# A change to a kernel

A Trainium2 kernel in raw Bass. Each change is traced through the code before it is run; then its result is given, and at the end why.

## The inputs

From the reference program:

~~~python
D_MODEL = 2048
BATCH = 1
SEQ = 512
DEPTH = 2
D_INNER_A = D_MODEL
SSD_HEAD_DIM = 64
SSD_HEADS = D_INNER_A // SSD_HEAD_DIM
SSD_GROUPS = 4
SSD_STATE = 128
SSD_CHUNK = 128
CONV_WIDTH = 4
CONV_DIM = D_INNER_A + 2 * SSD_GROUPS * SSD_STATE
D_INNER_B = D_MODEL
SGU_CHUNK = 128
SGU_GROUP_DIM = 128
SGU_GROUPS = D_INNER_B // SGU_GROUP_DIM
D_INNER_C = D_MODEL
SB_HEAD_DIM = 128
SB_HEADS = D_INNER_C // SB_HEAD_DIM
SB_BLOCK = 128
EVEN_IN = 2 * D_INNER_A + 2 * SSD_GROUPS * SSD_STATE + SSD_HEADS + 3 * D_INNER_B
ODD_IN = 4 * D_INNER_C
N_EVEN = (DEPTH + 1) // 2
N_ODD = DEPTH // 2
NORM_EPS = 1e-5
kernel_name = "hybrid_ssd_sgu_stickbreak_trunk"
_drawn_inputs = setup_inputs
def setup_inputs(seed: int = 0) -> dict:
    key = jax.random.key(seed)
    ks = jax.random.split(key, 20)
    f32 = jnp.float32
    nrm = lambda k, shp, sc: jax.random.normal(k, shp, f32) * sc
    dt = jnp.exp(jax.random.uniform(ks[5], (N_EVEN, SSD_HEADS), f32)
                 * (math.log(0.1) - math.log(0.001)) + math.log(0.001))
    return {
        "x": jax.random.normal(ks[0], (BATCH, SEQ, D_MODEL), f32),
        "norm_w": 1.0 + nrm(ks[1], (DEPTH, D_MODEL), 0.05),
        "final_norm_w": 1.0 + nrm(ks[2], (D_MODEL,), 0.05),
        "ev_w_in": nrm(ks[3], (N_EVEN, D_MODEL, EVEN_IN), D_MODEL ** -0.5),
        "ev_conv_w": nrm(ks[4], (N_EVEN, CONV_WIDTH, CONV_DIM), CONV_WIDTH ** -0.5),
        "ev_conv_b": nrm(ks[6], (N_EVEN, CONV_DIM), 0.02),
        "ev_dt_bias": dt + jnp.log(-jnp.expm1(-dt)),
        "ev_a_log": jnp.log(jax.random.uniform(ks[7], (N_EVEN, SSD_HEADS), f32, 1.0, 16.0)),
        "ev_d_skip": 1.0 + nrm(ks[8], (N_EVEN, SSD_HEADS), 0.1),
        "ev_ssd_norm_w": 1.0 + nrm(ks[9], (N_EVEN, D_INNER_A), 0.05),
        "ev_sgu_ln_w": 1.0 + nrm(ks[10], (N_EVEN, D_INNER_B), 0.05),
        "ev_sgu_ln_b": nrm(ks[11], (N_EVEN, D_INNER_B), 0.02),
        "ev_sgu_w": nrm(ks[12], (N_EVEN, SGU_GROUPS, SGU_CHUNK, SGU_CHUNK), SGU_CHUNK ** -0.5),
        "ev_sgu_b": 1.0 + nrm(ks[13], (N_EVEN, SGU_GROUPS, SGU_CHUNK), 0.1),
        "ev_w_out": nrm(ks[14], (N_EVEN, D_INNER_A + D_INNER_B, D_MODEL), (D_INNER_A + D_INNER_B) ** -0.5),
        "od_w_in": nrm(ks[15], (N_ODD, D_MODEL, ODD_IN), D_MODEL ** -0.5),
        "od_w_out": nrm(ks[16], (N_ODD, D_INNER_C, D_MODEL), D_INNER_C ** -0.5),
    }
def setup_inputs(seed=0):
    import zlib
    import numpy as np
    out = dict(_drawn_inputs(seed))
    spreads = {}
    factors = {'ev_conv_b': 3.199,
     'ev_sgu_ln_w': 7.038,
     'ev_sgu_ln_b': 27.805,
     'ev_ssd_norm_w': 2.742,
     'ev_sgu_b': 3.382}
    for name, (base, spread) in spreads.items():
        noise = np.random.default_rng([zlib.crc32(name.encode()), seed]).standard_normal(out[name].shape)
        drawn = base * np.exp(spread * noise) if base else spread * noise
        out[name] = __import__('jax').numpy.asarray(drawn.astype(out[name].dtype))
    for name, factor in factors.items():
        out[name] = (out[name] * factor).astype(out[name].dtype)
    return out
~~~

## The kernel

This version passes the check below. Parts that the changes do not touch are left out, as marked.

~~~python
from contextlib import ExitStack
import numpy as np
import concourse.bass as bass
from concourse import mybir
P = 128
D = 2048
T = 512
KT = D // P
HK = KT // 2
NCH = T // P
HEADS_A, PD, GROUPS, NST = 32, 64, 4, 128
RH = HEADS_A // GROUPS
HEADS_C = 16
EPS = 1e-5
# ... lines 15 to 20 stand in the diff
def trunk(nc, xT, weights, table, shapes, sgu_wT, sgu_rows, out):
    F32, F32R = mybir.dt.float32, mybir.dt.float32r
# ... lines 23 to 29 left out
    with ctx:
# ... lines 31 to 34 left out
        def sem(name):
            return ctx.enter_context(nc.semaphore(name))
        w_raw = sb("w_raw", [P, RING, HK * P])
        w_hi = sb("w_hi", [P, RING, HK * P], F32R)
        w_lo = sb("w_lo", [P, RING, HK * P], F32R)
        a_hi = sb("a_hi", [P, KT, T], F32R)
        a_lo = sb("a_lo", [P, KT, T], F32R)
        big = sb("big", [P, KT, T])
        res = sb("res", [P, KT, T])
        work = sb("work", [P, 7900])
        def part(off, n):
            return work[:, off:off + n]
        ident, ones, causal, strict, negmask = (part(P * n, P) for n in range(5))
        tab = part(640, C_END)
        tok = part(860, 384).rearrange("p (q c h) -> p q c h", q=3, c=NCH)
        rstd = part(1244, T)
        ssum = part(1756, T)
        S0 = 2268
        def ws(off, n=T):
            return part(S0 + off, n)
# ... lines 55 to 70 left out
        mv = res[:, 14, 384:392].rearrange("p (c s) -> p c s", c=NCH)
        vrs = res[:, 14, 392:400].rearrange("p (s c) -> p s c", s=2)
        vtok_st = res[:, 15, :]
        cu, cg, vst, mixt = ws(0), ws(512), [ws(1024), ws(1536)], ws(2048)
# ... lines 75 to 81 stand in the diff
        w_t = ws(3584, 2048).rearrange("p (j t) -> p j t", j=NCH)
        dt_x, dt_e, dt_u, dt_l, dt_v, dt_a, dt_cs, dt_w, dt_m = (big[0:HEADS_A, n, :] for n in range(9))
        ea = work[0:HEADS_A, S0:S0 + 1]
        x_tok = big[:, :, :].rearrange("p k t -> p (k t)").rearrange("p (c f) -> p c f", c=NCH)
        b_tok = res[:, 8:12, :]
        acc = [bank("acc0"), bank("acc1")]
        p_tr, p_s0, p_s1, p_y, p_st, p_tv = (bank(n) for n in ("p_tr", "p_s0", "p_s1", "p_y", "p_st", "p_tv"))
# ... lines 89 to 92 left out
        w_ready = sem("w_ready")
        w_used = sem("w_used")
        a_hi_ready = sem("a_hi_ready")
        a_ready = sem("a_ready")
        evacuated = sem("evacuated")
        conv_done = sem("conv_done")
        act_done = sem("act_done")
# ... lines 100 to 122 left out
        vst_loaded = [sem("vst_loaded0"), sem("vst_loaded1")]
        vnorm_ready = sem("vnorm_ready")
        mixin_ready, mix_done, yb_ready = sem("mixin_ready"), sem("mix_done"), sem("yb_ready")
        h_loaded = [sem("h_loaded0"), sem("h_loaded1")]
        h_ready = sem("h_ready")
        ya_loaded = [sem(f"ya_loaded{n}") for n in range(4)]
        hsq_ready, hsq_added = sem("hsq_ready"), sem("hsq_added")
# ... lines 130 to 136 stand in the diff
        def half(t):
            first, stride, reg = t
            return first // 2 if reg is None else reg * (stride // 2) + first // 2
        def at(t, c=0):
            return (t[0] + c, t[1], t[2])
        def slot(t, h):
            return (2 * t[0] + h) % RING
        def tile_of(buf, n):
            return buf[:, n, :] if isinstance(n, int) else buf[:, ds(n, 1), :].rearrange("p a t -> p (a t)")
        def dram_tile(buf, n):
            return buf[n] if isinstance(n, int) else buf[ds(n, 1)].rearrange("a p t -> (a p) t")
        def col(base, n):
            return tab[:, base + n:base + n + 1] if isinstance(n, int) else tab[:, ds(n + base, 1)]
        def ones_row(n):
            return ones[:, 0:1].to_broadcast([P, n])
        class Steps:
# ... lines 153 to 159 left out
            def loop(self, reg, per):
                self.base, self.k, self.reg, self.per = self.base + self.k, 0, reg, per
            def end(self, trips):
                assert self.k == self.per, f"{self.sem} takes {self.k} steps in a trip, not {self.per}"
                self.base, self.k, self.reg = self.base + self.per * trips, 0, None
        block = ctx.enter_context(nc.Block())
        @block.sync
        def _(sp):
# ... lines 168 to 242 left out
            for n in range(4):
                sp.dma_start(big[:, 4 * n:4 * n + 4, :],
                             ya_dram[4 * n:4 * n + 4].rearrange("k p t -> p k t")).then_inc(ya_loaded[n], 16)
            with sp.Fori(0, KT // 2 - 1) as i:
                for j in range(2):
                    load_weights((T_OB + 4 + j, 2, i))
                    sp.wait_ge(h_ready, i * 2 + (j + 1))
                    load_h(j, i * 2 + (j + 2))
            with sp.Fori(0, (T_END - 4 - T_OA + 2) // 2) as i:
# ... lines 252 to 267 stand in the diff
                    act.wait_ge(w_landed[s], half(t) * 16 + 16)
                    if t[0] >= 2:
                        act.wait_ge(w_used, lin(t, 2, h - 3))
                    A(w_hi[:, s, :], w_raw[:, s, :], ACT.Copy).then_inc(w_hi_ready, 1)
# ... lines 272 to 283 stand in the diff
            for k in range(KT):
                if k % 4 == 0:
                    act.wait_ge(x_landed[k // 4], 16)
                A(a_hi[:, k, :], big[:, k, :], ACT.Identity, scale=col(C_NW0, k)).then_inc(a_hi_ready, 1)
                if k == 3:
                    split((0, 0, None))
            split((1, 0, None))
            for k in range(KT):
                act.wait_ge(a_ready, k + 1)
# ... lines 293 to 298 stand in the diff
            A(dt_e, dt_e, ACT.Exp, scale=-1.0).then_inc(dt_act, 1)
            act.wait_ge(dt_dve, 2)
            A(dt_l, dt_u, ACT.Ln).then_inc(dt_act, 1)
            act.wait_ge(dt_dve, 3)
            A(dt_w, dt_w, ACT.Exp).then_inc(dt_act, 1)
            def copy_tokens(ordinal, dst):
                act.wait_ge(tr_done, ordinal + 1)
# ... lines 306 to 312 stand in the diff
            with act.Fori(0, GROUPS // 2) as i:
                for j in range(2):
                    t = (T_C + j, 2, i)
                    split(at(t, 2))
                    act.wait_ge(conv_done, lin(t))
                    A(tile_of(res, lin(t, 1, -T_B)), xs[(T_C + j) % 2], ACT.Silu).then_inc(act_done, 1)
# ... lines 319 to 334 left out
            with act.Fori(0, GROUPS) as g:
                for c in range(NCH):
# ... lines 337 to 346 left out
                    act.wait_ge(evacuated, lin(t, 1, 1))
                    A(vcv, vcv, ACT.Gelu_apprx_tanh).then_inc(act_done, 1)
                    act.wait_ge(v_stored, k * 16 + 16)
                    act.wait_ge(stats_done, k + 1)
                    act.wait_ge(tr_done, lin(t, 1, -20 + 1))
                    A(vtok_st, p_tr[:, :], ACT.Copy).then_inc(vtok_ready, 1)
                    act.wait_ge(y_gated, k + 2)
# ... lines 354 to 379 stand in the diff
                    act.wait_ge(hsq_added, added)
                A(sq2[par], tile_of(res, f), ACT.Square).then_inc(hsq_ready, 1)
# ... lines 382 to 393 stand in the diff
                step(A(lsp[:, 0:n], zb[:, 0:n], ACT.Abs))
                step(A(lsp[:, 0:n], lsp[:, 0:n], ACT.Exp, scale=-1.0))
                A(lsp[:, 0:n], lsp[:, 0:n], ACT.Ln, bias=1.0).then_inc(l_ready, 1)
            def weigh(j, h1):
                n = T if j == 2 else 3 * P
                act.wait_ge(e_ready, h1 * 3 + (j + 2))
                A(sc_t[:, 0:n], sc_t[:, 0:n], ACT.Exp).then_inc(w_soft, 1)
            def copy_weights(j, h1):
                act.wait_ge(wtr_done, h1 * 3 + (j + 2))
                src = p_tr[:, :].rearrange("p (j t) -> p j t", j=NCH)
                if j == 0:
                    act.wait_ge(pv_done, h1 + 1)
                    step(A(w_t[:, 0, 0:P], src[:, 0, :], ACT.Copy))
# ... lines 407 to 424 stand in the diff
                            act.wait_ge(v_taken, h)
                        A(v_new, p_tv[:, :], ACT.Copy).then_inc(vtr_copied, 1)
                    if attend and j < 3:
                        copy_weights(j, h - 1)
            root(3)
            head((T_AT, 0, None), 0, False)
            with act.Fori(1, HEADS_C - 1) as h:
                step.loop(h - 1, 7)
# ... lines 433 to 450 stand in the diff
            step = Steps(pool, pool_step)
            for n in range(GROUPS):
                pool.wait_ge(act_done, T_B + n)
                nc.gpsimd.tensor_copy(res[:, n, :], xs[(T_B + n) % 2]).then_inc(bc_stored, 1)
            pool.wait_ge(sum_done, 1)
            nc.gpsimd.memset(ssum, 0.0).then_inc(ysq_added, 1)
            pool.wait_ge(act_done, T_Z - 1)
# ... lines 458 to 462 left out
            def add_squares(c):
                chunk = slice(c * P, (c + 1) * P)
# ... lines 465 to 470 left out
            with pool.Fori(0, GROUPS) as g:
                step.loop(g, NCH * (NCH - 1))
                for c in range(NCH):
                    k = lin((c, NCH, g))
                    hs, chunk = ds(g * RH, RH), slice(c * P, (c + 1) * P)
# ... lines 476 to 517 left out
            pool.wait_ge(vtr_copied, 1)
            TT(v_cur, v_new, ones_row(T), ALU.mult).then_inc(v_taken, 1)
            with pool.Fori(1, HEADS_C) as h:
# ... lines 521 to 554 stand in the diff
                dve.wait_ge(root_ready, n)
                step(V.reciprocal(rstd, root_t))
                step(V.tensor_tensor(newt_t, rstd, rstd, ALU.mult))
                step(V.tensor_tensor(newt_t, newt_t, var_t, ALU.mult))
                step(V.tensor_scalar(newt_t, newt_t, -0.5, 1.5, ALU.mult, ALU.add))
# ... lines 560 to 566 stand in the diff
            for k in range(KT):
                dve.wait_ge(a_hi_ready, k + 1)
                V.scalar_tensor_tensor(a_lo[:, k, :], big[:, k, :], col(C_NW0, k), a_hi[:, k, :].bitcast(F32),
                                       ALU.mult, ALU.subtract).then_inc(a_ready, 1)
# ... lines 571 to 575 left out
            for k in range(2, KT):
# ... lines 577 to 579 left out
                    step(ins)
                else:
# ... lines 582 to 587 stand in the diff
            V.tensor_scalar(dt_x, dt_x, tab[0:HEADS_A, C_DTB:C_DTB + 1], None, ALU.add).then_inc(dt_dve, 1)
            step(V.memset(dt_m, 1.0))
            step(V.memset(dt_m.rearrange("p (c l) -> p c l", c=NCH)[:, :, 0:1], 0.0))
            dve.wait_ge(dt_act, 2)
            V.tensor_scalar(dt_u, dt_e, 1.0, None, ALU.add).then_inc(dt_dve, 1)
# ... lines 593 to 621 left out
                return tab[:, C_CW + 4 * n + tap:C_CW + 4 * n + tap + 1] if isinstance(n, int) else tab[:, ds(n * 4 + (C_CW + tap), 1)]
            def cb(n):
# ... lines 624 to 630 stand in the diff
                for j in range(2):
                    t = (T_C + j, 2, i)
                    split(at(t, 2))
                    conv(t, lin(t, 1, -1), [(tr_done, GROUPS), (bc_stored, GROUPS), (act_done, lin(t, 1, -2))])
            step.end(GROUPS // 2)
            dve.wait_ge(tr_done, GROUPS + 1)
# ... lines 637 to 656 left out
            with dve.Fori(0, GROUPS) as g:
                step.loop(g, 6)
                for c in range(NCH):
# ... lines 660 to 674 left out
                    for q in range(NCH):
                        dst = stats_flat(q, k)
# ... lines 677 to 681 left out
                    if c < NCH - 1:
# ... lines 683 to 685 left out
                        else:
                            dve.wait_ge(end_ready, k + 2)
                            step(V.tensor_tensor(state3, state3, end3, ALU.mult))
                            V.tensor_tensor(state, state, p_st[:, :], ALU.add).then_inc(state_ready, 1)
            step.end(GROUPS)
            dve.wait_ge(stats_done, KT + 1)
            for c in range(NCH):
                step(V.bn_aggr(mv[:, c, :], stats[:, c, :, :]))
            V.tensor_scalar(vrs[:, 1, :], mv[:, :, 1], EPS, None, ALU.add).then_inc(ln_var, 1)
# ... lines 695 to 740 stand in the diff
                blocks = [(0, P), (P, 3 * P)] if j == 0 else [(0, n)]
                dve.wait_ge(l_ready, h1 * 3 + (j + 1))
                step(V.scalar_tensor_tensor(lsp[:, 0:n], zb[:, 0:n], 0.0, lsp[:, 0:n], ALU.max, ALU.add))
                for _, end in blocks:
                    step(V.tensor_tensor(lsp[:, end - P:end], lsp[:, end - P:end], strict, ALU.mult))
                dve.wait_ge(wtr_done, h1 * 3 + (j + 1))
                for start, end in blocks:
                    step(V.tensor_tensor_scan(sc_t[:, start:end][:, ::-1], ones_row(end - start), lsp[:, start:end][:, ::-1],
                                              0.0, ALU.mult, ALU.add))
                step(V.tensor_tensor(sc_t[:, 0:n], zb[:, 0:n], sc_t[:, 0:n], ALU.subtract))
                for b, (_, end) in enumerate(blocks):
                    ins = V.tensor_tensor(sc_t[:, end - P:end], sc_t[:, end - P:end], negmask, ALU.add)
                    if b < len(blocks) - 1:
                        step(ins)
                    else:
                        ins.then_inc(e_ready, 1)
            def gate(h1):
# ... lines 758 to 765 stand in the diff
                        if attend:
                            dve.wait_ge(vtr_done, h)
                        evacuate(tj, v_t)
# ... lines 769 to 779 stand in the diff
            with dve.Fori(1, HEADS_C - 1) as h:
                step.loop(h - 1, 15)
# ... lines 782 to 822 stand in the diff
            def transposes(src, ordinal):
                if not (isinstance(ordinal, int) and ordinal == 0):
# ... lines 825 to 828 left out
            for s in (scores_done, states_done, y_done, wtr_done, pv_done):
                pe.sem_inc(s, 1)
            project((0, 0, None), 0)
# ... lines 832 to 845 stand in the diff
                for c in range(NCH):
                    o = (q * NCH + c) * HEADS_A
                    ins = nc.tensor.transpose(p_tr[:, o:o + HEADS_A], src[:, c * P:(c + 1) * P], ident[0:HEADS_A, 0:HEADS_A])
# ... lines 849 to 858 left out
            with pe.Fori(0, GROUPS) as g:
                for c in range(NCH):
# ... lines 861 to 876 left out
                    for j in range(NCH):
                        cols = slice(j * P, (j + 1) * P)
# ... lines 879 to 926 left out
            def scores(j, h1):
                zb = p_s1 if j == 1 else p_s0
                pe.wait_ge(evacuated, h1 * 4 + (T_AT + 4))
                pe.wait_ge(e_ready, h1 * 3 + (2 if j == 2 else 1))
                at_col = 0
                for b in ((0, 1), (2,), (3,))[j]:
                    n = (b + 1) * P
                    ins = M(zb[:, at_col:at_col + n], q_t[:, b * P:n], k_t[:, 0:n], start=True, stop=True)
                    at_col += n
                ins.then_inc(z_done, 1)
            def turn_weights(j, h1):
                pe.wait_ge(w_soft, h1 * 3 + (j + 1))
                pe.wait_ge(wtr_copied, h1 * 3 + (j + 1))
                for b in range(4 if j == 2 else 3):
                    ins = nc.tensor.transpose(p_tr[:, b * P:(b + 1) * P], sc_t[:, b * P:(b + 1) * P], ident)
                ins.then_inc(wtr_done, 1)
# ... lines 943 to 949 left out
            def head(t, h, attend, ahead=4):
                for j in range(4):
                    if attend and j < 3:
                        scores(j, h - 1)
                    if j < ahead:
                        project(at(t, j + 1))
                    if attend:
                        turn_weights(j, h - 1) if j < 3 else attend_values(h - 1)
                    if j == 0:
                        pe.wait_ge(evacuated, lin(t, 1, 1))
                        if attend:
                            pe.wait_ge(vtr_copied, h)
                        for c in range(NCH):
                            ins = nc.tensor.transpose(p_tv[:, c * P:(c + 1) * P], v_t[:, c * P:(c + 1) * P], ident)
                        ins.then_inc(vtr_done, 1)
            head((T_AT, 0, None), 0, False)
            with pe.Fori(1, HEADS_C - 1) as h:
# ... lines 967 to 981 stand in the diff
def _per_feature(v):
# ... lines 983 to 1025 left out
~~~

## The check

Each version is built for the chip and then run in the instruction-level simulator with its race detector on. The run must end, and the outputs must be finite and agree with the reference within bounds. A version can fail by a data race, a semaphore race, a deadlock, NaN or inf, wrong values, a read of memory that it has not written, or a refusal by the build. The simulator fills memory that was never written with NaN and refuses most reads of bytes that still belong to an earlier tile. The race detector takes semaphore waits and drains, with what follows from them, as order. Queue order serves between TensorE's matmuls and transposes, except in the row-tile case below; on another engine it does not order a compute instruction's write after an earlier compute instruction's read, whatever the distance. It also counts as data races, when nothing orders them, two engines on one PSUM bank and 32-partition quadrant, reads included; two matmuls from different row tiles of one tiling mode into one bank and quadrant; and two Pool instructions in which different Q7 cores both read or both write the same 16 partitions, the cores being counted from each operand's start partition. A wait on an engine's compute instruction covers its earlier compute instructions. Most reads of SBUF or PSUM bytes last written under another tensor's name are refused, padding included.

## Change 1, to the kernel above

~~~diff
--- before.py
+++ after.py
@@ -15,6 +15,7 @@
 NCONV = 24
 T_DT, T_B, T_C, T_X, T_Z, T_V, T_UG, T_OB, T_OA, T_AT, T_OO, T_END = (
     0, 1, 5, 9, 25, 41, 57, 89, 105, 121, 185, 201)
+OUT_BY_POOL = (2, 5, 8, 11, 14)
 RING = 4
 C_NW0, C_NW1, C_FNW, C_SSDW, C_CW, C_CB, C_D, C_DTB, C_ALOG, C_END = (
     0, 16, 32, 48, 64, 160, 184, 216, 217, 218)
@@ -75,7 +76,8 @@
         sguw = [ws(2560, 512), ws(3072, 512)]
         hst = [ws(0), ws(512)]
         sq2 = [ws(1024), ws(1536)]
-        ot = [ws(2048), ws(2560)]
+        ot = ws(2048)
+        fvar, froot, frstd, fnewt = (part(S0 + 2560 + n * NCH, NCH) for n in range(4))
         q_t, k_t, v_t = ws(0), ws(512), ws(1024)
         v_new, v_cur = ws(1536), ws(2048)
         lsp, sc_t = ws(2560), ws(3072)
@@ -130,7 +132,12 @@
         g_silu, vtr_done, vtr_copied, v_taken = (sem(n) for n in ("g_silu", "vtr_done", "vtr_copied", "v_taken"))
         z_done, l_ready, e_ready, w_soft = (sem(n) for n in ("z_done", "l_ready", "e_ready", "w_soft"))
         wtr_done, wtr_copied, pv_done, yo_ready = (sem(n) for n in ("wtr_done", "wtr_copied", "pv_done", "yo_ready"))
-        out_ready, out_stored = sem("out_ready"), [sem("out_stored0"), sem("out_stored1")]
+        fvar_ready, froot_ready, frstd_ready = (sem(n) for n in ("fvar_ready", "froot_ready", "frstd_ready"))
+        fsum_done, spread_done, spread_copied = (sem(n) for n in ("fsum_done", "spread_done", "spread_copied"))
+        weighted = sem("weighted")
+        out_dve, out_pool, out_stored = sem("out_dve"), sem("out_pool"), sem("out_stored")
+        def bank_of(t):
+            return {2: p_s0, 3: p_s1, T_OO + 2: p_tv}.get(t[0], acc[t[0] % 2]) if t[2] is None else acc[t[0] % 2]
         def lin(t, k=1, c=0):
             first, stride, reg = t
             return k * first + c if reg is None else reg * (k * stride) + (k * first + c)
@@ -252,16 +259,17 @@
                 for j in range(2):
                     load_weights((T_OA - 2 + 4 + j, 2, i))
             for f in range(KT):
-                sp.wait_ge(out_ready, f + 1)
-                sp.dma_start(out[f], ot[f % 2]).then_inc(out_stored[f % 2], 16)
-            for n in range(2):
-                sp.wait_ge(out_stored[n], 16 * (KT // 2))
+                by_pool = f in OUT_BY_POOL
+                done = sum((n in OUT_BY_POOL) == by_pool for n in range(f + 1))
+                sp.wait_ge(out_pool if by_pool else out_dve, done)
+                sp.dma_start(out[f], res[:, f, :]).then_inc(out_stored, 16)
+            sp.wait_ge(out_stored, 16 * KT)
         @block.scalar
         def _(act):
             A = nc.scalar.activation
             step = Steps(act, act_step)
-            def split(t):
-                for h in range(2):
+            def split(t, halves=(0, 1)):
+                for h in halves:
                     if t[0] >= T_END:
                         break
                     s = slot(t, h)
@@ -272,12 +280,16 @@
             def root(n):
                 act.wait_ge(var_ready, n)
                 A(root_t, var_t, ACT.Sqrt).then_inc(root_ready, 1)
-            def high_parts(src, scale_at):
-                with act.Fori(0, KT) as k:
+            def high_parts(src, scale_at, first, end):
+                for k in range(first, end):
                     if scale_at is None:
-                        A(tile_of(a_hi, k), tile_of(src, k), ACT.Copy).then_inc(a_hi_ready, 1)
+                        A(a_hi[:, k, :], src[:, k, :], ACT.Copy).then_inc(a_hi_ready, 1)
                     else:
-                        A(tile_of(a_hi, k), tile_of(src, k), ACT.Identity, scale=col(scale_at, k)).then_inc(a_hi_ready, 1)
+                        A(a_hi[:, k, :], src[:, k, :], ACT.Identity, scale=col(scale_at, k)).then_inc(a_hi_ready, 1)
+            def first_high_parts(src, scale_at, t):
+                act.wait_ge(w_used, 2 * t[0] + 1)
+                high_parts(src, scale_at, 0, HK)
+                split(at(t, 2), (0,))
             for s in (ysq_ready, wtr_copied, end_ready):
                 act.sem_inc(s, 1)
             act.wait_ge(const_landed, 32)
@@ -293,6 +305,7 @@
                 A(big[:, k, :], big[:, k, :], ACT.Square).then_inc(sq_ready, 1)
             split((2, 0, None))
             root(1)
+            split((3, 0, None))
             A(ea, tab[0:HEADS_A, C_ALOG:C_ALOG + 1], ACT.Exp).then_inc(dt_act, 1)
             act.wait_ge(dt_dve, 1)
             step(A(dt_e, dt_x, ACT.Abs))
@@ -306,7 +319,8 @@
                 A(dst, p_tr[:, :].rearrange("p (c f) -> p c f", c=NCH), ACT.Copy).then_inc(tr_free, 1)
             for n in range(GROUPS):
                 t = (T_B + n, 0, None)
-                split(at(t, 2))
+                if n != 1:
+                    split(at(t, max(2, 3 - n)))
                 act.wait_ge(conv_done, t[0])
                 A(xs[t[0] % 2], xs[t[0] % 2], ACT.Silu).then_inc(act_done, 1)
                 copy_tokens(n, b_tok[:, :, n * P:(n + 1) * P])
@@ -354,26 +368,42 @@
                     A(xd, zya, ACT.Square).then_inc(ysq_ready, 1)
             act.wait_ge(ln_var, 1)
             A(vrs[:, 0, :], vrs[:, 1, :], ACT.Sqrt).then_inc(ln_root, 1)
-            with act.Fori(0, KT // 2) as i:
+            def u_and_g(tu, last=False):
+                tg = at(tu, 1)
+                split(at(tu, 2))
+                act.wait_ge(evacuated, lin(tu, 1, 1))
+                A(cu, cu, ACT.Gelu_apprx_tanh).then_inc(act_done, 1)
+                if last:
+                    act.wait_ge(yb_ready, HK)
+                    first_high_parts(big, None, tg)
+                else:
+                    split(at(tg, 2))
+                act.wait_ge(evacuated, lin(tg, 1, 1))
+                A(cg, cg, ACT.Silu).then_inc(act_done, 1)
+            with act.Fori(0, KT // 2 - 1) as i:
                 for n in range(2):
-                    tu, tg = (T_UG + 2 * n, 4, i), (T_UG + 2 * n + 1, 4, i)
-                    split(at(tu, 2))
-                    act.wait_ge(evacuated, lin(tu, 1, 1))
-                    A(cu, cu, ACT.Gelu_apprx_tanh).then_inc(act_done, 1)
-                    split(at(tg, 2))
-                    act.wait_ge(evacuated, lin(tg, 1, 1))
-                    A(cg, cg, ACT.Silu).then_inc(act_done, 1)
+                    u_and_g((T_UG + 2 * n, 4, i))
+            u_and_g((T_OB - 4, 0, None))
+            u_and_g((T_OB - 2, 0, None), True)
             act.wait_ge(w_used, 2 * T_OB)
+            act.wait_ge(yb_ready, KT - 1)
+            high_parts(big, None, HK, KT - 1)
             act.wait_ge(yb_ready, KT)
-            high_parts(big, None)
+            high_parts(big, None, KT - 1, KT)
+            split((T_OB + 1, 0, None), (1,))
             root(2)
-            with act.Fori(0, KT // 2) as i:
+            with act.Fori(0, KT // 2 - 1) as i:
                 for j in range(2):
                     split((T_OB + 2 + j, 2, i))
+            split((T_OA, 0, None))
+            for n in range(2):
+                act.wait_ge(ya_loaded[n], 16)
+            first_high_parts(big, C_SSDW, (T_OA - 1, 0, None))
             act.wait_ge(w_used, 2 * T_OA)
-            for n in range(4):
+            for n in range(2, 4):
                 act.wait_ge(ya_loaded[n], 16)
-            high_parts(big, C_SSDW)
+            high_parts(big, C_SSDW, HK, KT)
+            split((T_OA + 1, 0, None), (1,))
             def square_h(par, f, ready, added):
                 act.wait_ge(h_ready, ready)
                 if added is not None:
@@ -382,12 +412,19 @@
             for j in range(2):
                 split((T_OA + 2 + j, 0, None))
                 square_h(j, j, KT + j + 1, None)
-            with act.Fori(1, KT // 2) as i:
+            with act.Fori(1, KT // 2 - 1) as i:
                 for j in range(2):
                     split((T_OA + 2 + j, 2, i))
                     square_h(j, i * 2 + j, i * 2 + (KT + j + 1), i * 2 + (j - 1))
+            split((T_AT, 0, None))
+            square_h(0, KT - 2, 2 * KT - 1, KT - 3)
+            first_high_parts(res, C_NW1, (T_AT - 1, 0, None))
             act.wait_ge(w_used, 2 * T_AT)
-            high_parts(res, C_NW1)
+            high_parts(res, C_NW1, HK, KT - 1)
+            act.wait_ge(h_ready, 2 * KT)
+            high_parts(res, C_NW1, KT - 1, KT)
+            square_h(1, KT - 1, 2 * KT, KT - 2)
+            split((T_AT + 1, 0, None), (1,))
             def softplus(j, h1):
                 zb, n = (p_s1 if j == 1 else p_s0), (T if j == 2 else 3 * P)
                 act.wait_ge(z_done, h1 * 3 + (j + 1))
@@ -407,18 +444,20 @@
                     A(w_t[:, 0:2, P:2 * P], src[:, 1:3, :], ACT.Copy).then_inc(wtr_copied, 1)
                 else:
                     A(w_t[:, 0:j + 2, (j + 1) * P:(j + 2) * P], src[:, 0:j + 2, :], ACT.Copy).then_inc(wtr_copied, 1)
-            def head(t, h, attend):
+            def silu_g(t, h):
+                act.wait_ge(evacuated, lin(t, 1, 2))
+                A(tile_of(big, h), tile_of(big, h), ACT.Silu).then_inc(g_silu, 1)
+            def head(t, h, attend, slots=4):
                 if attend:
                     nc.scalar.preload_act_table_set("natural_log_exp_and_others")
-                for j in range(4):
+                for j in range(slots):
                     if attend and j < 3:
                         softplus(j, h - 1)
                     split(at(t, j + 2))
                     if attend and j < 3:
                         weigh(j, h - 1)
                     if j == 3:
-                        act.wait_ge(evacuated, lin(t, 1, 2))
-                        A(tile_of(big, h), tile_of(big, h), ACT.Silu).then_inc(g_silu, 1)
+                        silu_g(t, h)
                     if j == 0:
                         act.wait_ge(vtr_done, h + 1)
                         if attend:
@@ -433,18 +472,48 @@
                 head((T_AT, 4, h), h, True)
             step.end(HEADS_C - 2)
             last = HEADS_C - 1
-            head((T_AT + 4 * last, 0, None), last, True)
-            nc.scalar.preload_act_table_set("natural_log_exp_and_others")
-            for j in range(3):
-                softplus(j, last)
-                weigh(j, last)
-                copy_weights(j, last)
+            t = (T_AT + 4 * last, 0, None)
+            head(t, last, True, 2)
+            softplus(2, last - 1)
+            split(at(t, 4))
+            act.wait_ge(w_used, 2 * T_OO - 1)
+            act.wait_ge(yo_ready, last)
+            high_parts(big, None, 0, 4)
+            weigh(2, last - 1)
+            high_parts(big, None, 4, 6)
+            copy_weights(2, last - 1)
+            high_parts(big, None, 6, HK)
+            split(at(t, 5), (0,))
+            act.wait_ge(w_used, 2 * T_OO)
+            high_parts(big, None, HK, last - 1)
+            act.wait_ge(yo_ready, last + 1)
+            high_parts(big, None, last - 1, last)
+            split(at(t, 5), (1,))
+            softplus(0, last)
+            weigh(0, last)
+            split(at(t, 6), (0,))
+            copy_weights(0, last)
+            softplus(1, last)
+            weigh(1, last)
+            copy_weights(1, last)
+            softplus(2, last)
+            weigh(2, last)
+            copy_weights(2, last)
+            silu_g(t, last)
+            nc.scalar.preload_act_table_set("sqrt_and_others")
             act.wait_ge(yo_ready, HEADS_C + 1)
-            high_parts(big, None)
+            high_parts(big, None, last, KT)
+            split(at(t, 6), (1,))
             for f in range(KT):
-                split((T_OO + 2 + f, 0, None))
+                if f > 0:
+                    split((T_OO + 2 + f, 0, None))
                 square_h(f % 2, f, 2 * KT + f + 1, KT + f - 1)
-            root(4)
+                if f in OUT_BY_POOL:
+                    A(res[:, f, :], res[:, f, :], ACT.Identity, scale=col(C_FNW, f)).then_inc(weighted, 1)
+            act.wait_ge(fvar_ready, 1)
+            A(froot, fvar, ACT.Sqrt).then_inc(froot_ready, 1)
+            act.wait_ge(spread_done, 2)
+            A(rstd, p_s0[:, :], ACT.Copy).then_inc(spread_copied, 1)
         @block.gpsimd
         def _(pool):
             TT = nc.gpsimd.tensor_tensor
@@ -521,34 +590,39 @@
                 pool.wait_ge(vtr_copied, h + 1)
                 pool.wait_ge(pv_done, h + 1)
                 TT(v_cur, v_new, ones_row(T), ALU.mult).then_inc(v_taken, 1)
-            with pool.Fori(0, KT // 2) as i:
-                step.loop(i, 2)
-                for j in range(2):
-                    pool.wait_ge(hsq_ready, i * 2 + (KT + j + 1))
-                    step(TT(ssum, ssum, sq2[j], ALU.add))
-                    pool.sem_inc(hsq_added, 1)
-            step.end(KT // 2)
+            for f in range(KT - 1):
+                pool.wait_ge(hsq_ready, KT + f + 1)
+                step(TT(ssum, ssum, sq2[f % 2], ALU.add))
+                pool.sem_inc(hsq_added, 1)
+            pool.wait_ge(spread_copied, 1)
+            pool.wait_ge(weighted, len(OUT_BY_POOL))
+            for f in OUT_BY_POOL:
+                TT(res[:, f, :], res[:, f, :], rstd, ALU.mult).then_inc(out_pool, 1)
         @block.vector
         def _(dve):
             V = nc.vector
             step = Steps(dve, dve_step)
-            def split(t):
-                for h in range(2):
+            def split(t, halves=(0, 1)):
+                for h in halves:
                     if t[0] >= T_END:
                         break
                     s = slot(t, h)
                     dve.wait_ge(w_hi_ready, lin(t, 2, h + 1))
                     V.tensor_tensor(w_lo[:, s, :], w_raw[:, s, :], w_hi[:, s, :].bitcast(F32),
                                     ALU.subtract).then_inc(w_ready, 1)
-            def low_parts(src, scale_at, base):
-                with dve.Fori(0, KT) as k:
-                    dve.wait_ge(a_hi_ready, k + (base + 1))
-                    hi = tile_of(a_hi, k).bitcast(F32)
+            def low_parts(src, scale_at, n, first, end):
+                for k in range(first, end):
+                    dve.wait_ge(a_hi_ready, n * KT + k + 1)
+                    hi = a_hi[:, k, :].bitcast(F32)
                     if scale_at is None:
-                        V.tensor_tensor(tile_of(a_lo, k), tile_of(src, k), hi, ALU.subtract).then_inc(a_ready, 1)
+                        V.tensor_tensor(a_lo[:, k, :], src[:, k, :], hi, ALU.subtract).then_inc(a_ready, 1)
                     else:
-                        V.scalar_tensor_tensor(tile_of(a_lo, k), tile_of(src, k), col(scale_at, k), hi,
+                        V.scalar_tensor_tensor(a_lo[:, k, :], src[:, k, :], col(scale_at, k), hi,
                                                ALU.mult, ALU.subtract).then_inc(a_ready, 1)
+            def first_low_parts(src, scale_at, n, t):
+                dve.wait_ge(w_used, 2 * t[0] + 1)
+                low_parts(src, scale_at, n, 0, HK)
+                split(at(t, 2), (0,))
             def inverse_root(n):
                 dve.wait_ge(sum_done, n)
                 V.tensor_scalar(var_t, p_st[:, :], 1.0 / D, EPS, ALU.mult, ALU.add).then_inc(var_ready, 1)
@@ -560,7 +634,7 @@
                 step(V.tensor_tensor(rstd, rstd, newt_t, ALU.mult))
             def evacuate(t, dst):
                 dve.wait_ge(w_used, lin(t, 2, 2))
-                V.tensor_tensor(dst, acc[t[0] % 2][:, :], rstd, ALU.mult).then_inc(evacuated, 1)
+                V.tensor_tensor(dst, bank_of(t)[:, :], rstd, ALU.mult).then_inc(evacuated, 1)
             for s in (state_ready, e_ready, yo_ready, g_ready, y_gated, stats_done, clamp_ready):
                 dve.sem_inc(s, 1)
             dve.wait_ge(const_landed, 32)
@@ -582,6 +656,7 @@
                     ins.then_inc(sum_ready, 1)
             split((2, 0, None))
             inverse_root(1)
+            split((3, 0, None))
             dve.wait_ge(w_used, 2)
             V.tensor_tensor(dt_x, acc[0][0:HEADS_A, :], rstd[0:HEADS_A, :], ALU.mult).then_inc(evacuated, 1)
             dve.wait_ge(evacuated, 1)
@@ -624,7 +699,8 @@
                 return col(C_CB, n)
             for n in range(GROUPS):
                 t = (T_B + n, 0, None)
-                split(at(t, 2))
+                if n != 1:
+                    split(at(t, max(2, 3 - n)))
                 conv(t, n, [(tr_done, n - 1), (bc_stored, n - 1)] if n >= 2 else [])
             with dve.Fori(0, GROUPS // 2) as i:
                 step.loop(i, 6)
@@ -695,46 +771,71 @@
             dve.wait_ge(ln_root, 1)
             V.reciprocal(vrs[:, 1, :], vrs[:, 0, :]).then_inc(ln_root, 1)
             dve.wait_ge(ln_root, 2)
-            with dve.Fori(0, KT // 2) as i:
+            def mixed_tile(n, i, tu, last=False):
+                tg = at(tu, 1)
+                dve.wait_ge(vst_loaded[n], i * 48 + 48)
+                for c in range(NCH):
+                    v_c = vst[n][:, c * P:(c + 1) * P]
+                    ins = V.tensor_scalar(v_c, v_c, mv[:, c, 0:1], vrs[:, 1, c:c + 1], ALU.subtract, ALU.mult)
+                ins.then_inc(vnorm_ready, 1)
+                split(at(tu, 2))
+                evacuate(tu, cu)
+                if last:
+                    first_low_parts(big, None, 1, tg)
+                else:
+                    split(at(tg, 2))
+                evacuate(tg, cg)
+                dve.wait_ge(mix_done, i * 2 + (n + 1))
+                step(V.tensor_tensor(mixt.rearrange("p (c l) -> p c l", c=NCH), p_y[:, :].rearrange("p (c l) -> p c l", c=NCH),
+                                     sguw[n][:, 3 * P:4 * P].unsqueeze(1).to_broadcast([P, NCH, P]), ALU.add))
+                dve.wait_ge(act_done, lin(tg))
+                step(V.tensor_tensor(mixt, mixt, cu, ALU.mult))
+                V.tensor_tensor(tile_of(big, i * 2 + n), mixt, cg, ALU.mult).then_inc(yb_ready, 1)
+            with dve.Fori(0, KT // 2 - 1) as i:
                 step.loop(i, 4)
                 for n in range(2):
-                    tu, tg = (T_UG + 2 * n, 4, i), (T_UG + 2 * n + 1, 4, i)
-                    dve.wait_ge(vst_loaded[n], i * 48 + 48)
-                    for c in range(NCH):
-                        v_c = vst[n][:, c * P:(c + 1) * P]
-                        ins = V.tensor_scalar(v_c, v_c, mv[:, c, 0:1], vrs[:, 1, c:c + 1], ALU.subtract, ALU.mult)
-                    ins.then_inc(vnorm_ready, 1)
-                    split(at(tu, 2))
-                    evacuate(tu, cu)
-                    split(at(tg, 2))
-                    evacuate(tg, cg)
-                    dve.wait_ge(mix_done, i * 2 + (n + 1))
-                    step(V.tensor_tensor(mixt.rearrange("p (c l) -> p c l", c=NCH), p_y[:, :].rearrange("p (c l) -> p c l", c=NCH),
-                                         sguw[n][:, 3 * P:4 * P].unsqueeze(1).to_broadcast([P, NCH, P]), ALU.add))
-                    dve.wait_ge(act_done, lin(tg))
-                    step(V.tensor_tensor(mixt, mixt, cu, ALU.mult))
-                    V.tensor_tensor(tile_of(big, i * 2 + n), mixt, cg, ALU.mult).then_inc(yb_ready, 1)
-            step.end(KT // 2)
-            low_parts(big, None, KT)
+                    mixed_tile(n, i, (T_UG + 2 * n, 4, i))
+            step.end(KT // 2 - 1)
+            mixed_tile(0, KT // 2 - 1, (T_OB - 4, 0, None))
+            mixed_tile(1, KT // 2 - 1, (T_OB - 2, 0, None), True)
+            dve.wait_ge(yb_ready, KT)
+            low_parts(big, None, 1, HK, KT)
+            split((T_OB + 1, 0, None), (1,))
             inverse_root(2)
-            with dve.Fori(0, KT // 2) as i:
+            def first_sum(j, i, t):
+                dve.wait_ge(w_used, lin(t, 2, 2))
+                dve.wait_ge(h_loaded[j], i * 16 + 16)
+                V.tensor_tensor(tile_of(res, i * 2 + j), acc[t[0] % 2][:, :], hst[j], ALU.add).then_inc(h_ready, 1)
+                dve.wait_ge(h_ready, i * 2 + (j + 1))
+                dve.sem_inc(evacuated, 1)
+            with dve.Fori(0, KT // 2 - 1) as i:
                 for j in range(2):
                     t = (T_OB + j, 2, i)
                     split(at(t, 2))
-                    dve.wait_ge(w_used, lin(t, 2, 2))
-                    dve.wait_ge(h_loaded[j], i * 16 + 16)
-                    V.tensor_tensor(tile_of(res, i * 2 + j), acc[t[0] % 2][:, :], hst[j], ALU.add).then_inc(h_ready, 1)
-                    dve.wait_ge(h_ready, i * 2 + (j + 1))
-                    dve.sem_inc(evacuated, 1)
-            low_parts(big, C_SSDW, 2 * KT)
-            with dve.Fori(0, KT // 2) as i:
+                    first_sum(j, i, t)
+            split((T_OA, 0, None))
+            first_sum(0, KT // 2 - 1, (T_OA - 2, 0, None))
+            first_low_parts(big, C_SSDW, 2, (T_OA - 1, 0, None))
+            first_sum(1, KT // 2 - 1, (T_OA - 1, 0, None))
+            low_parts(big, C_SSDW, 2, HK, KT)
+            split((T_OA + 1, 0, None), (1,))
+            def second_sum(j, i, t):
+                evacuate(t, ot)
+                dve.wait_ge(evacuated, lin(t, 1, 1))
+                V.tensor_tensor(tile_of(res, i * 2 + j), tile_of(res, i * 2 + j), ot, ALU.add).then_inc(h_ready, 1)
+            with dve.Fori(0, KT // 2 - 1) as i:
                 for j in range(2):
                     t = (T_OA + j, 2, i)
                     split(at(t, 2))
-                    evacuate(t, ot[0])
-                    dve.wait_ge(evacuated, lin(t, 1, 1))
-                    V.tensor_tensor(tile_of(res, i * 2 + j), tile_of(res, i * 2 + j), ot[0], ALU.add).then_inc(h_ready, 1)
-            low_parts(res, C_NW1, 3 * KT)
+                    second_sum(j, i, t)
+            split((T_AT, 0, None))
+            second_sum(0, KT // 2 - 1, (T_AT - 2, 0, None))
+            dve.wait_ge(h_ready, 2 * KT - 1)
+            first_low_parts(res, C_NW1, 3, (T_AT - 1, 0, None))
+            second_sum(1, KT // 2 - 1, (T_AT - 1, 0, None))
+            dve.wait_ge(h_ready, 2 * KT)
+            low_parts(res, C_NW1, 3, HK, KT)
+            split((T_AT + 1, 0, None), (1,))
             inverse_root(3)
             def soft(j, h1):
                 zb, n = (p_s1 if j == 1 else p_s0), (T if j == 2 else 3 * P)
@@ -758,8 +859,14 @@
                 dve.wait_ge(pv_done, h1 + 2)
                 dve.wait_ge(g_silu, h1 + 1)
                 V.tensor_tensor(tile_of(big, h1), p_y[:, :], tile_of(big, h1), ALU.mult).then_inc(yo_ready, 1)
-            def head(t, h, attend):
-                for j in range(4):
+            def take_q_k(tj, j, h, attend):
+                if attend:
+                    dve.wait_ge(z_done, h * 3)
+                dve.wait_ge(w_used, lin(tj, 2, 2))
+                V.scalar_tensor_tensor(q_t if j == 2 else k_t, acc[tj[0] % 2][:, :], P ** -0.5 if j == 2 else 1.0, rstd,
+                                       ALU.mult, ALU.mult).then_inc(evacuated, 1)
+            def head(t, h, attend, slots=4):
+                for j in range(slots):
                     tj = at(t, j)
                     split(at(tj, 2))
                     if j == 0:
@@ -769,11 +876,7 @@
                     elif j == 1:
                         evacuate(tj, tile_of(big, h))
                     else:
-                        if attend:
-                            dve.wait_ge(z_done, h * 3)
-                        dve.wait_ge(w_used, lin(tj, 2, 2))
-                        V.scalar_tensor_tensor(q_t if j == 2 else k_t, acc[tj[0] % 2][:, :], P ** -0.5 if j == 2 else 1.0, rstd,
-                                               ALU.mult, ALU.mult).then_inc(evacuated, 1)
+                        take_q_k(tj, j, h, attend)
                     if attend:
                         soft(j, h - 1) if j < 3 else gate(h - 1)
             head((T_AT, 0, None), 0, False)
@@ -782,41 +885,62 @@
                 head((T_AT, 4, h), h, True)
             step.end(HEADS_C - 2)
             last = HEADS_C - 1
-            head((T_AT + 4 * last, 0, None), last, True)
-            for j in range(3):
-                soft(j, last)
+            t = (T_AT + 4 * last, 0, None)
+            head(t, last, True, 3)
+            low_parts(big, None, 4, 0, HK)
+            take_q_k(at(t, 3), 3, last, True)
+            split(at(t, 5), (0,))
+            gate(last - 1)
+            low_parts(big, None, 4, HK, last)
+            split(at(t, 5), (1,))
+            soft(0, last)
+            split(at(t, 6), (0,))
+            soft(1, last)
+            soft(2, last)
             gate(last)
-            low_parts(big, None, 4 * KT)
+            dve.wait_ge(yo_ready, HEADS_C + 1)
+            low_parts(big, None, 4, last, KT)
+            split(at(t, 6), (1,))
             for f in range(KT):
                 t = (T_OO + f, 0, None)
-                split(at(t, 2))
+                if f > 0:
+                    split(at(t, 2))
                 dve.wait_ge(w_used, lin(t, 2, 2))
-                V.tensor_tensor(res[:, f, :], res[:, f, :], acc[t[0] % 2][:, :], ALU.add).then_inc(h_ready, 1)
+                V.tensor_tensor(res[:, f, :], res[:, f, :], bank_of(t)[:, :], ALU.add).then_inc(h_ready, 1)
                 dve.wait_ge(h_ready, 2 * KT + f + 1)
                 dve.sem_inc(evacuated, 1)
-            inverse_root(4)
+            dve.wait_ge(fsum_done, 1)
+            V.tensor_scalar(fvar, p_st[:, 0:NCH], 1.0 / D, EPS, ALU.mult, ALU.add).then_inc(fvar_ready, 1)
+            dve.wait_ge(froot_ready, 1)
+            step(V.reciprocal(frstd, froot))
+            step(V.tensor_tensor(fnewt, fvar, frstd, ALU.mult))
+            step(V.scalar_tensor_tensor(fnewt, fnewt, -0.5, frstd, ALU.mult, ALU.mult))
+            V.scalar_tensor_tensor(frstd, fnewt, 1.5, frstd, ALU.add, ALU.mult).then_inc(frstd_ready, 1)
+            dve.wait_ge(spread_done, 1)
             for f in range(KT):
-                if f >= 2:
-                    dve.wait_ge(out_stored[f % 2], 16 * (f // 2))
-                V.scalar_tensor_tensor(ot[f % 2], res[:, f, :], col(C_FNW, f), rstd, ALU.mult, ALU.mult).then_inc(out_ready, 1)
+                if f not in OUT_BY_POOL:
+                    V.scalar_tensor_tensor(res[:, f, :], res[:, f, :], col(C_FNW, f), p_y[:, :], ALU.mult, ALU.mult).then_inc(out_dve, 1)
         @block.tensor
         def _(pe):
             M = nc.tensor.matmul
+            def products(t, k, first_of=None, behind=None):
+                out_t, s, cols = bank_of(t), slot(t, k // HK), slice(k % HK * P, (k % HK + 1) * P)
+                if first_of is not None:
+                    pe.wait_ge(a_ready, first_of * KT + k + 1)
+                ins = M(out_t[:, :], w_hi[:, s, cols], a_hi[:, k, :], start=(k == 0), stop=False)
+                if behind is not None:
+                    ins.then_inc(behind, 1)
+                M(out_t[:, :], w_hi[:, s, cols], a_lo[:, k, :], start=False, stop=False)
+                return M(out_t[:, :], w_lo[:, s, cols], a_hi[:, k, :], start=False, stop=(k == KT - 1))
             def project(t, first_of=None):
-                out_t = acc[t[0] % 2]
-                if t[0] >= 2:
+                if t[0] in (T_B + 3, T_C):
+                    pe.wait_ge(evacuated, t[0] - 3)
+                elif t[0] > 3:
                     pe.wait_ge(evacuated, lin(t, 1, -1))
                 for h in range(2):
-                    s = slot(t, h)
                     pe.wait_ge(w_ready, lin(t, 2, h + 1))
                     for kk in range(HK):
-                        k = h * HK + kk
-                        if first_of is not None:
-                            pe.wait_ge(a_ready, first_of * KT + k + 1)
-                        cols = slice(kk * P, (kk + 1) * P)
-                        M(out_t[:, :], w_hi[:, s, cols], a_hi[:, k, :], start=(k == 0), stop=False)
-                        M(out_t[:, :], w_hi[:, s, cols], a_lo[:, k, :], start=False, stop=False)
-                        ins = M(out_t[:, :], w_lo[:, s, cols], a_hi[:, k, :], start=False, stop=(k == KT - 1))
+                        ins = products(t, h * HK + kk, first_of)
                     ins.then_inc(w_used, 1)
             def sum_squares():
                 M(p_st[:, :], ones, ssum, start=True, stop=True).then_inc(sum_done, 1)
@@ -832,14 +956,14 @@
             project((1, 0, None))
             pe.wait_ge(sum_ready, 1)
             sum_squares()
+            project((T_B + 1, 0, None))
             for n in range(GROUPS):
                 t = (T_B + n, 0, None)
-                project(at(t, 1))
+                project(at(t, 2))
                 pe.wait_ge(act_done, t[0])
                 transposes(xs[t[0] % 2], n)
-            with pe.Fori(0, GROUPS // 2) as i:
-                for j in range(2):
-                    project((T_C + j + 1, 2, i))
+            for n in range(2, GROUPS + 1):
+                project((T_C + n, 0, None))
             pe.wait_ge(dt_ready, 2)
             pe.wait_ge(tr_free, GROUPS)
             for q, src in enumerate((dt_cs, dt_v, dt_w)):
@@ -967,15 +1091,45 @@
                 head((T_AT, 4, h), h, True)
             last = HEADS_C - 1
             head((T_AT + 4 * last, 0, None), last, True, 3)
-            for j in range(3):
-                scores(j, last)
-                turn_weights(j, last)
+            t0, t1, t2 = ((T_OO + f, 0, None) for f in range(3))
+            def part_of(t, first, end, first_of):
+                pe.wait_ge(w_ready, lin(t, 2, 1 + first // HK))
+                for k in range(first, end):
+                    ins = products(t, k, first_of)
+                return ins
+            pe.wait_ge(evacuated, T_OO - 1)
+            part_of(t0, 0, HK, 4).then_inc(w_used, 1)
+            scores(0, last)
+            part_of(t0, HK, last, 4)
+            turn_weights(0, last)
+            scores(1, last)
+            part_of(t1, 0, HK, None)
+            turn_weights(1, last)
+            scores(2, last)
+            part_of(t1, HK, last, None)
+            turn_weights(2, last)
             attend_values(last)
-            project((T_OO, 0, None), 4)
-            for f in range(1, KT):
+            pe.wait_ge(vtr_copied, HEADS_C)
+            part_of(t2, 0, HK, None)
+            products(t0, last, 4).then_inc(w_used, 1)
+            products(t1, last, None, w_used).then_inc(w_used, 1)
+            pe.wait_ge(w_ready, lin(t2, 2, 2))
+            products(t2, HK, None, w_used)
+            part_of(t2, HK + 1, KT, None).then_inc(w_used, 1)
+            for f in range(3, KT):
                 project((T_OO + f, 0, None))
-            pe.wait_ge(hsq_added, 2 * KT)
-            sum_squares()
+            pe.wait_ge(hsq_added, 2 * KT - 1)
+            pe.wait_ge(hsq_ready, 2 * KT)
+            for c in range(NCH):
+                chunk = slice(c * P, (c + 1) * P)
+                M(p_st[:, c:c + 1], ssum[:, chunk], ones[:, 0:1], start=True, stop=False)
+                ins = M(p_st[:, c:c + 1], sq2[(KT - 1) % 2][:, chunk], ones[:, 0:1], start=False, stop=True)
+            ins.then_inc(fsum_done, 1)
+            pe.wait_ge(frstd_ready, 1)
+            for dst in (p_y, p_s0):
+                for c in range(NCH):
+                    ins = M(dst[:, c * P:(c + 1) * P], frstd[:, c:c + 1].to_broadcast([P, P]), ident, start=True, stop=True)
+                ins.then_inc(spread_done, 1)
 def _tiles(w):
     n = w.shape[1] // P
     return w.reshape(2, HK, P, n, P).transpose(3, 0, 2, 1, 4).reshape(2 * n, P, HK * P)
~~~

### Trace

1. The hunks in order.
 - `OUT_BY_POOL`: five output tiles, 2, 5, 8, 11 and 14.
 - `ot` becomes one buffer; `fvar, froot, frstd, fnewt` are [P, 4] pieces of `work` at S0+2560, over `lsp`.
 - New semaphores, and `bank_of`: tile 2 in `p_s0`, 3 in `p_s1`, 187 in `p_tv`.
 - Sync: stores come straight from `res`, after `out_dve` or `out_pool`.
 - ACT: `split` takes halves, `high_parts` is unrolled, `first_high_parts` starts after half 0 of the last tile; early splits move; the U/G, OB, OA and attention ends are peeled; `Identity` in place on `res[:, f, :]`; new final root and `rstd` copy.
 - Pool: 15 square sums, then five products with `rstd`.
 - DVE: mirrors of the ACT splits and low parts, a small final root, outputs in place in `res`.
 - PE: `products`, early projections one tile ahead, T_OO tiles 0 to 2 interleaved with head 15, column sums and spreading matmuls.

2. Do the early splits and projections advance? PE runs tiles 0, 1, sums, 2, then 3, 4, 5, 6 in the loop, then 7, 8, 9. ACT splits 2, 3, then `at(t, max(2, 3 - n))`: n=0 gives 4, n=1 none, n=2 gives 5, n=3 gives 6. Split 3 waits `w_used` 3 and 4 (tile 1). Split 4 waits 5 and 6 (tile 2, needing nothing from the convolution). Split 5 waits 7 and 8 (tile 3). DVE matches. Tile 4 in `acc[0]` waits `evacuated` 1; tile 5 waits 2; tile 6 waits 5, which is tile 4's evacuation. Tiles 2 and 3 have their own banks. This closes on `pe.wait_ge(evacuated, t[0] - 3)`.

3. May `a_hi` and `a_lo` 0..7 be overwritten during tile 88? `first_high_parts` waits `w_used` 2*88+1 = 177, so half 0 of tile 88 is done and half 1 reads only k 8..15. It reads `big` 0..7 after `yb_ready` 8. The low parts wait `a_hi_ready` 17 and up. Split (90, half 0) needs 2*90-3 = 177. The upper half waits 178, and k=15 waits `yb_ready` 16. The range is covered without a gap.

4. OB and OA ends. At OB the peeled part splits 105, sums tile 103, waits `w_used` 209, and writes lows 0..7 before summing tile 104. `a_hi_ready` starts at 33, matching n=2. At OA, ACT squares f=14 after `h_ready` 31 and `hsq_added` 13, then makes highs 0..7 after `w_used` 241. DVE produces `h_ready` 31 first, so no cycle. Is `ot` rewritten for tile 120 before its earlier reader finishes? `dve.wait_ge(h_ready, 2 * KT - 1)` orders that same-engine write after read. In the loop the order comes through ACT: it waits `h_ready` before the next split, and DVE waits `w_hi_ready` for that split.

5. Last attention head, t = 181. ACT waits `w_used` 369, which is half 0 of tile 184; PE projects 184 before `turn_weights(2, 14)`, so it needs no `weigh(2, 14)`. `yo_ready` starts at 1, hence 15 means heads 0..13 are gated, enough for `big` 0..7. High 14 waits 16, and DVE's `gate(14)` precedes its low 14. PE needs `w_ready` 371 to 374 for tiles 185 and 186; both are split before `soft(0, 15)`. The first half of 187 waits `w_used` 371, given after tile 185's first half. `w_ready` 375 comes after `soft(0, 15)`, which is fed by `scores(0, last)`, issued earlier on PE. No cycle appears.

6. Does `w_used` keep its count? 371 comes after t0 half 0; 372 after t0 k=15; 373 from t1's first matmul at k=15; 374 from its last; 375 behind t2 k=8; 376 at the end. Split (187, half 1) needs 372, available once high and low 15 exist. Bank `p_tv` is free after `vtr_copied` 16. `project` of 188 waits `evacuated` 187, so `acc[0]` has been read.

7. Final sums. Pool adds f=0..14, giving `hsq_added` 31; PE waits 31 and `hsq_ready` 32 and adds `sq2[1]` itself. Each column starts with `start=True`; this clears bits, not data (the Trainium skill, "PSUM — Partial Sum Buffer"), and earlier columns are complete. The root algebra gives r(1.5 - 0.5vr²). The spread computes out[m, n] = frstd[n]: correct orientation. `p_y` and `p_s0` were last read before `frstd_ready`. Pool reads `rstd` in SBUF, not PSUM. `fvar` over `lsp` is safe: the scans are stepped, and ACT's write was awaited through `l_ready`.

8. Does square f=1 overwrite `v_new` while Pool still copies it? The deciding wait inside `attend_values` is left out; ACT reaches the square only after `yo_ready` 17, beyond `pv_done`. The printed lines show no fault.

9. The in-place weighting. For f=2, ACT issues `square_h(0, 2, 35, 17)`: wait `h_ready` 35, wait `hsq_added` 17, then `A(sq2[par], tile_of(res, f), ACT.Square).then_inc(hsq_ready, 1)`. The next instruction is `A(res[:, f, :], res[:, f, :], ACT.Identity, scale=col(C_FNW, f)).then_inc(weighted, 1)`. It writes `res[:, 2, :]`, which the Square reads. What orders that write after the read? The Identity would need a wait on `hsq_ready` 19 or something following from it. ACT has no wait between the two: neither `step` nor a semaphore. The waits before the Square precede its own read and cannot cover it. `hsq_added` 17 concerns f=0; the 19 that would prove square 2 consumed is waited only by square f=4, after the Identity.

10. Could queue order close it? The check says that on an engine other than TensorE, queue order does not order a write after an earlier read, whatever the distance. Other in-place ACT writes shown have a wait: the initial Square over `big` has `act.wait_ge(a_ready, k + 1)`, which implies the earlier ACT read finished. Here there is none. The same pair recurs at f = 5, 8, 11 and 14.

11. Remaining users of those tiles: Pool waits `weighted` 5, DVE skips them, and sync waits `out_pool`. DVE's in-place outputs come after `fsum_done`, which covers all the Squares. Only the ACT pair is open.

12. Weighing. No deadlock, count error or illegal operand was found. The unordered Square read and Identity write of `res[:, 2, :]` exists on every schedule and is met before the final sums. The values would probably be right, but the race detector should report a data race on ACT in `res`.

Verdict before the run: it fails with a data race (chance of passing: 6 in 100).

### Result

The version passed the check.

## Why change 1 passed

A near version failed with a data race:

~~~text
PsumBankConflict: PSUM bank conflict (core 0): Activation READ(p_y) and the earlier DVE READ(p_y) both use PSUM bank 5, partitions 0-31, and nothing orders them: the earlier instruction is DVE instruction #1539 and engine Activation is only synchronized with DVE instructions through #1528.
[cut]
~~~

From that version to this one:

~~~diff
--- before.py
+++ after.py
@@ -513,6 +513,6 @@
             act.wait_ge(fvar_ready, 1)
             A(froot, fvar, ACT.Sqrt).then_inc(froot_ready, 1)
-            act.wait_ge(spread_done, 1)
-            A(rstd, p_y[:, :], ACT.Copy).then_inc(spread_copied, 1)
+            act.wait_ge(spread_done, 2)
+            A(rstd, p_s0[:, :], ACT.Copy).then_inc(spread_copied, 1)
         @block.gpsimd
         def _(pool):
@@ -1127,7 +1127,8 @@
             ins.then_inc(fsum_done, 1)
             pe.wait_ge(frstd_ready, 1)
-            for c in range(NCH):
-                ins = M(p_y[:, c * P:(c + 1) * P], frstd[:, c:c + 1].to_broadcast([P, P]), ident, start=True, stop=True)
-            ins.then_inc(spread_done, 1)
+            for dst in (p_y, p_s0):
+                for c in range(NCH):
+                    ins = M(dst[:, c * P:(c + 1) * P], frstd[:, c:c + 1].to_broadcast([P, P]), ident, start=True, stop=True)
+                ins.then_inc(spread_done, 1)
 def _tiles(w):
     n = w.shape[1] // P
~~~

The likeliest break was the final spread of the inverse root. DVE's eleven output products read `p_y` while ACT copies the same values into `rstd` for Pool. The near version had ACT read `p_y` too, after `spread_done` 1. Its message names ACT READ(p_y) and DVE instruction #1539 READ(p_y) in bank 5, partitions 0-31. The rule, from the check and the PSUM page, is that two engines on one bank and quadrant must be ordered, reads included. ACT was synchronized with DVE only through #1528, likely the `frstd_ready` producer; the eleven ids after it match the eleven DVE outputs.

Here `for dst in (p_y, p_s0)` makes a second copy, and `A(rstd, p_s0[:, :], ACT.Copy)` behind `act.wait_ge(spread_done, 2)` reads it. DVE may start at `spread_done` 1, because PE is then writing only `p_s0`.

The pair the trace blamed, Square then Identity on `res[:, f, :]`, passed although no wait stands between them. The printed write-after-read rule does not explain that. Likely the detector accepts an in-order instruction that rewrites elementwise, over the same pattern, what the previous one read; the run does not isolate this. The skill calls ScalarE strict FIFO but also says back-to-back ACTIVATEs overlap by about 93 ns, so the pass settles nothing about the chip.

The trace in hindsight. Steps 10 and 12 went wrong. The facts in 9 are right: `A(sq2[par], tile_of(res, f), ACT.Square)` and `A(res[:, f, :], res[:, f, :], ACT.Identity, ...)` have no wait between them. Step 10 took the sentence on queue order as certain to fire on this pair, and step 12 made that a race "on every schedule". The run refutes that as a forecast of this checker. The printed code shows only the mitigating shape: adjacent ACT instructions, identical pattern, each element read before its own rewrite. It does not by itself prove that the checker would accept this, so lower certainty was due.

Step 7 missed the real risk. It checked that `p_y` and `p_s0` had no late readers before the spread, but never asked which engines read each bank after it. The DVE product with `p_y[:, :]` and the ACT copy from `p_s0[:, :]` show why two banks exist.

To carry over. When one PSUM result is handed to two engines, check the readers against each other by bank and quadrant as well as against the writer. Hold a same-queue write-after-read in which the later instruction itself reads and rewrites in place the identical elementwise pattern as uncertain, not as a sure race report.
